# A change to a kernel

A Trainium2 kernel in raw Bass. Each change is traced through the code before it is run; then its result is given, and at the end why.

## The inputs

From the reference program:

~~~python
D_MODEL = 1024
BATCH = 1
SEQ = 256
DEPTH = 2
CHUNK = 64
PLE_DIM = 256
EPS = 1e-6
NEG_INF = -1e30
RET_HEADS = 4
RET_QK_DIM = 64
RET_V_DIM = 128
RET_ROPE_THETA = 10000.0
CA_HEADS = 8
CA_HEAD_DIM = 64
CA_BACK_CHUNKS = 8
CA_MAX_REL = 128
SW_Q_HEADS = 16
SW_KV_HEADS = 2
SW_HEAD_DIM = 64
SW_WINDOW = 128
SW_BACK_CHUNKS = SW_WINDOW // CHUNK - 1
ROPE_THETA = 500000.0
ROPE_DIM = SW_HEAD_DIM // 4
MOE_GROUPS = 4
MOE_EXPERTS_PER_GROUP = 4
MOE_TOP_K = 2
MOE_D_FF = 512
N_EVEN = (DEPTH + 1) // 2
N_ODD = DEPTH // 2
EVEN_IN_WIDTH = 2 * RET_HEADS * RET_QK_DIM + 2 * RET_HEADS * RET_V_DIM + 3 * CA_HEADS * CA_HEAD_DIM
EVEN_MIX_WIDTH = RET_HEADS * RET_V_DIM + CA_HEADS * CA_HEAD_DIM
ODD_IN_WIDTH = (SW_Q_HEADS + 2 * SW_KV_HEADS) * SW_HEAD_DIM
ODD_MIX_WIDTH = SW_Q_HEADS * SW_HEAD_DIM
kernel_name = "hybrid_streaming_retention_chunkattn_swa_hmoe"
~~~

The reference program's inputs, by name, type and shape:

~~~text
x: float32 [1, 256, 1024]
p: float32 [2, 1, 256, 256]
norm_mix: float32 [2, 1024]
norm_ffn: float32 [2, 1024]
norm_ple: float32 [2, 1024]
final_norm: float32 [1024]
even_w_in: float32 [1, 1024, 3072]
even_ret_gn: float32 [1, 512]
even_rel_bias: float32 [1, 8, 257]
even_w_out: float32 [1, 1024, 1024]
odd_w_qkv: float32 [1, 1024, 1280]
odd_b_qkv: float32 [1, 1280]
odd_sinks: float32 [1, 16]
odd_w_out: float32 [1, 1024, 1024]
odd_b_out: float32 [1, 1024]
moe_w_group: float32 [2, 1024, 4]
moe_b_group: float32 [2, 4]
moe_w_router: float32 [2, 1024, 4, 4]
moe_b_router: float32 [2, 4, 4]
moe_w_gate: float32 [2, 4, 4, 1024, 512]
moe_w_up: float32 [2, 4, 4, 1024, 512]
moe_w_down: float32 [2, 4, 4, 512, 1024]
ple_w_proj: float32 [2, 256, 1024]
ple_w_gate: float32 [2, 1024, 1024]
~~~

## The kernel

This version passes the check below. Parts that the changes do not touch are left out, as marked.

~~~python
from contextlib import ExitStack
import numpy as np
import concourse.bass as bass
from concourse import mybir
F32 = mybir.dt.float32
F32R = mybir.dt.float32r
I32 = mybir.dt.int32
ALU = mybir.AluOpType
ACT = mybir.ActivationFunctionType
AX = mybir.AxisListType
P = 128
D = 1024
KD = D // P
SEQ = 256
TT = SEQ // P
EPS = 1e-6
NEG = -1e30
CHUNK = 64
# ... lines 19 to 25 left out
G, E = 4, 4
NE = G * E
# ... lines 28 to 31 left out
SLOTS = 2 * SEQ
LAST = SLOTS - BLK
# ... lines 34 to 38 left out
U_GATE0, U_HALVES0, U_QKV, U_OUT1 = 60, 62, 63, 65
# ... lines 40 to 47 left out
def place_units():
    slot, before, landed, second = {}, {}, {}, {}
    last, firsts, seconds = {}, [0] * NSLOT, [0] * NSLOT
    def place(n, s):
        slot[n], before[n] = s, last.get(s)
        last[s] = n
        firsts[s] += 32 if n in (U_OUT1, U_OUT1 + 1) else 16
# ... lines 55 to 62 left out
    for u0, after, slots in ((U_MOE0, U_GATE0, BETWEEN_SLOTS), (U_MOE1, U_GATE1, END_SLOTS)):
        for q, n in enumerate(n for n in expert_units(u0) if n not in OUTSIDE):
            place(n, MOE_SLOTS[q % NSLOT])
        for n, s in enumerate(slots):
            place(after + n, s)
# ... lines 68 to 75 stand in the diff
    c[:, C_ID:C_ID + P] = np.eye(P)
    c[:, C_LOW:C_LOW + P] = i[:, None] < i[None, :]
    c[:, C_ONE:C_ONE + P] = 1.0
    first = i < CHUNK
    c[:, C_M0:C_M0 + P] = np.where(first[:, None] & ~first[None, :], NEG, 0.0)
    c[:, C_LESS:C_LESS + 16] = (np.arange(4)[None, :] < np.arange(4)[:, None]).reshape(16)
    def rotary(dim, theta):
        half = dim // 2
        inv = np.float32(theta) ** (-np.arange(half, dtype=np.float32) / np.float32(half))
        ang = (np.arange(SEQ, dtype=np.float32)[:, None] * inv[None, :]).astype(np.float32)
        co, si = np.cos(ang), np.sin(ang)
        tile = lambda a: a.reshape(TT, P, dim).transpose(1, 0, 2).reshape(P, TT * dim)
        return tile(np.concatenate([co, co], 1)), tile(np.concatenate([-si, si], 1))
    c[:, C_COSR:C_COSR + 128], c[:, C_SINR:C_SINR + 128] = rotary(64, 10000.0)
# ... lines 90 to 95 stand in the diff
        g = 1.0 - 2.0 ** (-5.0 - h)
        seen = (q // CHUNK)[None, :] >= (i // CHUNK)[:, None]
        dec[:, n] = np.where(seen, g ** np.abs(q[None, :] - i[:, None]), 0.0) * HD ** -0.5
    return c, dec.reshape(P, RH * SEQ).astype(np.float32)
# ... lines 100 to 125 left out
def build(nc, x, p, norm_mix, norm_ffn, norm_ple, final_norm, even_w_in, even_ret_gn, even_rel_bias, even_w_out,
# ... lines 127 to 131 left out
    with ExitStack() as ctx:
        def sb(name, shape, dt=F32):
            return ctx.enter_context(nc.sbuf_tensor(name, shape, dt))
        named = {}
        def sem(name):
            if name not in named:
                named[name] = ctx.enter_context(nc.semaphore(name))
            return named[name]
        W = sb("weights", [P, NSLOT, UN])
        H = sb("residual", [P, TT, D])
        XB = sb("normalised", [P, 2 * TT * D])
# ... lines 143 to 149 stand in the diff
        NSK = sb("minus_sinks", [P, SH])[:, :]
        HALF = sb("minus_half", [P, 8])
        RT = sb("router_temps", [P, 480])
        TBL = sb("block_table", [1, 17 + 2 * MAXOV], I32)
# ... lines 154 to 157 left out
        SROW = sb("token_slots", [P, 2, SEQ])[:, :, :]
        WROW = sb("token_gates", [P, 2, SEQ])[:, :, :]
        YS = sb("expert_outputs", [P, 2, FF], F32R)
        ACTO = sb("hidden_turned_odd", [P, KF, BLK])[:, :, :]
        ACTT = (sb("hidden_turned", [P, KF, BLK])[:, :, :], ACTO)
        SPREAD = sb("spread_gates", [P, 2 * SEQ])[:, :]
        PTMP = SPREAD[:, 0:SEQ]
        PT2 = sb("scatter_onehots", [P, 2, SEQ], F32R)
        TH, US = (sb(name, [P, 256])[:, :] for name in ("gate_tanh", "hidden"))
        AG = C[:, C_COSR:C_COSR + 256]
        PHT = sb("gather_onehots", [P, TT, SLOTS], F32R)
        with nc.sbuf_tensor("ple_weights_first", [P, D], F32) as WP0:
            pass
        XE = sb("expert_rows", [P, 2, KD, BLK])
        XO = XE[:, 0, :, :]
        XD = sb("weights_rest", [P, 2 * D])
        WP1 = XD[:, D:2 * D]
# ... lines 175 to 180 stand in the diff
        B = [ctx.enter_context(nc.psum_tensor(f"bank{n}", [P, 512], F32)) for n in range(8)]
        XT = XB[:, TT * D:2 * TT * D].rearrange("p (k s) -> p k s", k=KD)
        ident = C[:, C_ID:C_ID + P]
        def ar(a, b):
            return AR[:, a:b]
        SCR = W[:, 6:8, :].rearrange("p n u -> p (n u)")
        AQT = ar(0, 1024).rearrange("p (c s) -> p c s", c=4)
        AKT = ar(1024, 2048).rearrange("p (c s) -> p c s", c=4)
        AV = ar(2048, 3072).rearrange("p (t n) -> p t n", t=TT)
        RT4 = ar(3072, 4096).rearrange("p (c s) -> p c s", c=4)
        RVV = ar(4096, 5120).rearrange("p (t n) -> p t n", t=TT)
        GATE = ar(5120, 6144).rearrange("p (t n) -> p t n", t=TT)
# ... lines 193 to 195 left out
        STG = [XB[:, n * 1024:(n + 1) * 1024].rearrange("p (t n) -> p t n", t=TT) for n in range(2)]
# ... lines 197 to 206 left out
        BNS = RT[:, 0:48].rearrange("p (t h n) -> p t h n", t=TT, h=RH)
        BNA = RT[:, 48:64].rearrange("p (t h n) -> p t h n", t=TT, h=RH)
        BNE = RT[:, 64:72]
        BNR = RT[:, 72:80]
        HR0 = RT[:, 180:182]
        QR0 = RT[:, 182:184]
        RSTD_ROW = RT[:, 184:440]
        Q1 = ar(5120, 7168).rearrange("p (t n) -> p t n", t=TT)
        Q1T = ar(0, 2048).rearrange("p (c s) -> p c s", c=8)
        KV = ar(2048, 2560).rearrange("p (t n) -> p t n", t=TT)
        KDUP = ar(2560, 3072).rearrange("p (t g r n) -> p t g r n", t=TT, g=SKV, r=2)
        RB1 = ar(3072, 3648).rearrange("p (t h n) -> p t h n", t=TT, h=SH + SKV)
        VM = ar(3648, 3776)
        BQ = ar(3840, 5120)
        BO = ar(3840, 4864)
        K1T = ar(7168, 7680).rearrange("p (g s) -> p g s", g=SKV)
        K1M = ar(7680, 7936).rearrange("p (g s) -> p g s", g=SKV)
        SC1 = [XB[:, 512 * n:512 * n + 512] for n in range(2)]
        PT1 = [ar(5120 + 512 * n, 5632 + 512 * n) for n in range(2)]
        JUNK = XB[:, 1024:2048]
# ... lines 227 to 232 stand in the diff
        PINT = ar(6656, 7168).rearrange("p (k s) -> p k s", k=2)
        PIN = ar(6144, 6656).rearrange("p (t n) -> p t n", t=TT)
        WPL = (WP0[:, :], WP1)
        SIDE = ((XB[:, 0:512], XB[:, 512:1024]), (ar(6144, 6656), XB[:, 3584:4096]))
        THG = ar(0, 2048).rearrange("p (t n) -> p t n", t=TT)
        FW = ar(4096, 5120)
# ... lines 239 to 244 stand in the diff
            return bank[:, :].rearrange("p (k s) -> p k s", k=4)
        def h_done(event, t):
            return 4 * event + 2 * t + 2
        def unit(n):
            return W[:, SLOT[n], :]
        def used(n):
# ... lines 251 to 262 left out
            if n < U_OUT1:
                return "qkv_ready", 5 + n - U_QKV
            return "out1_ready", 3 + n - U_OUT1
# ... lines 266 to 278 left out
        def _(sp):
# ... lines 280 to 288 left out
            def cols(n, w, a, width=512):
# ... lines 290 to 299 left out
            def load(srcs, e, m, dst, done):
                s = srcs[m][e]
                if m < 2:
                    sp.dma_start(dst, s.rearrange("(p k) f -> p (k f)", p=P)).then_inc(done, 16)
                else:
                    sp.dma_start(dst.rearrange("p (j n) -> p j n", j=2), s.rearrange("(j p c) d -> p j (c d)", j=2, c=2))\
                        .then_inc(done, 16)
            def experts(l, u0):
                srcs = (wg_d, wu_d, wd_d)
                def load_half(e, m, n, half, done):
# ... lines 310 to 314 left out
                    sp.dma_start(dst, src).then_inc(done, 16)
                def half_reusable(n, half):
                    m = BEFORE[n]
                    before = [(l0, *divmod(m - u, 3)) for l0, u in ((0, U_MOE0), (1, U_MOE1))
# ... lines 319 to 322 left out
                    else:
                        l0, e0, m0 = before[0]
                        done = ("y_halves", "y_ready") if m0 == 2 else ("gate_up_halves", "gate_up_ready")
                        sp.wait_ge(sem(done[half]), NE * l0 + e0 + 1)
# ... lines 327 to 338 left out
                for e in range(NE):
                    if e == 3:
# ... lines 341 to 343 left out
                        sp.dma_start(side_product[l, :, 0, :], XB[:, 0:D]).then_inc(sem("side_first_stored"), 16)
# ... lines 345 to 391 left out
            for quarter in range(4):
                if quarter == 2:
                    sp.dma_start(H[:, 1, :], x[0, P:SEQ, :]).then_inc(sem("x1_landed"), 16)
# ... lines 395 to 397 left out
            sp.dma_start(C[:, P:], const[:, P:]).then_inc(sem("const_landed"), 16)
# ... lines 399 to 416 left out
            paired_rows(U_OUT1, odd_w_out[0], 0)
            paired_rows(U_OUT1 + 1, odd_w_out[0], 512)
# ... lines 419 to 421 left out
            sp.dma_start(out[0, tok(0), :], OUTB[:, 0, :]).then_inc(sem("stored"), 16)
            sp.wait_ge(sem("out_ready"), 2)
            sp.dma_start(out[0, tok(1), 512:D], OUTB[:, 1, 512:D]).then_inc(sem("stored"), 16)
            sp.wait_ge(sem("stored"), 48)
        @block.gpsimd
        def _(pool):
# ... lines 428 to 430 left out
            def power(kn):
                for t in range(TT):
                    pool.wait_ge(sem("ms_ready"), 2 * kn + t + 1)
                    pool.tensor_tensor(rstd(kn, t), ST[:, kn, 2 + t:3 + t], HALF[:, 0:1], ALU.pow)\
# ... lines 435 to 446 left out
            for l in range(2):
                pool.dma_start(WR[:, l, :, 0:4], moe_w_group[l].rearrange("(p k) g -> p k g", p=P)).then_inc(small, 16)
                pool.dma_start(WR[:, l, :, 4:20],
                               moe_w_router[l].rearrange("(p k) g e -> p k (g e)", p=P)).then_inc(small, 16)
                pool.dma_start(BR[:, l, 0:4], bcast(moe_b_group[l:l + 1, :])).then_inc(small, 16)
                pool.dma_start(BR[:, l, 4:20], bcast(moe_b_router[l:l + 1].rearrange("l g e -> l (g e)")))\
                    .then_inc(small, 16)
            pool.dma_start(SK[:, :], bcast(odd_sinks)).then_inc(small, 16)
            pool.wait_ge(sem("bias_moved"), 16)
            pool.dma_start(BIAS, toeplitz(skewed)).then_inc(sem("bias_moved"), 16)
            def side_rows(l):
# ... lines 458 to 464 stand in the diff
                          allow_small_or_imprecise_dtypes=True).then_inc(sem("iota_ready"), 1)
                pool.wait_ge(sem("moe_ready"), 2 * (l + 1))
                if l == 0:
# ... lines 468 to 485 left out
        def _(pe):
            def transposes(kn, t, banks):
# ... lines 488 to 491 left out
                for half in range(2):
                    for kk in range(4):
                        mm = pe.transpose(B[banks[half]][:, tok(kk)], H[:, t, 4 * half + kk:D:KD], ident)
                    mm.then_inc(sem("hT_ready"), 1)
# ... lines 496 to 513 stand in the diff
                for k in range(2 * quarter, 2 * quarter + 2):
                    mm = pe.matmul(B[0][:, :], XT[:, k, tok(0)], w[:, k, :], start=(k == 0), stop=(k == KD - 1))
                return mm
            def in_unit(u, t):
# ... lines 518 to 522 left out
            def turned_unit(u, pair):
# ... lines 524 to 527 left out
                w = unit(U_IN + u).rearrange("p (k n) -> p k n", k=KD)
                for c in range(2):
                    for k in range(KD):
                        mm = pe.matmul(B[2 * (u % 2) + pair][:, c * SEQ:(c + 1) * SEQ], w[:, k, tok(2 * pair + c)],
                                       XT[:, k, :], start=(k == 0), stop=(k == KD - 1))
                mm.then_inc(sem("in_ready"), 1)
            def rstd_row():
                for t in range(TT):
                    mm = pe.matmul(B[4][:, tok(t)], rstd(0, t).to_broadcast([P, P]), ident, start=True, stop=True)
                mm.then_inc(sem("rqk_turned"), 1)
            def turn(src, banks, name):
                for c in range(4):
                    for t in range(TT):
                        mm = pe.transpose(B[banks[c // 2]][:, (c % 2) * SEQ + t * P:(c % 2) * SEQ + (t + 1) * P],
# ... lines 542 to 544 left out
            def turn_rows(src, t, bank, name):
                for c in range(4):
                    mm = pe.transpose(B[bank][:, tok(c)], src[:, t, c * P:(c + 1) * P], ident)
# ... lines 548 to 669 left out
            project_rows(U_OUT0 + 1, 0, 1, "out0_ready")
            mixed0(1)
            def experts(l, u0):
                kn, out, done = 3 * l + 1, (U_OUT0, U_OUT1)[l], f"out{l}_ready"
# ... lines 674 to 682 stand in the diff
                        for t in range(TT):
                            mm = pe.transpose(B[1][:, k * SEQ + t * P:k * SEQ + (t + 1) * P], PIN[:, t, k * P:(k + 1) * P], ident)
                    mm.then_inc(sem("pT_ready"), 1)
                def side_part(t, half, k):
                    mm = pe.matmul(B[4 + 2 * t + half][:, :], PINT[:, k, tok(t)], WPL[k][:, half * 512:(half + 1) * 512],
                                   start=(k == 0), stop=(k == 1))
                    if k == 1:
                        mm.then_inc(sem("side_ready"), 1)
                if l == 0:
                    project_rows(out, 1, 2, done)
# ... lines 693 to 722 stand in the diff
                def gathered(group, t):
                    if group == 0:
                        pe.wait_ge(sem("onehots_ready"), 2 * l + t + 1)
                    if group == 0 or t == 1:
                        pe.wait_ge(sem("hs_low"), 3 * l + 1 + t * (group + 1))
                    for k in range(4 * group, 4 * group + 4):
                        if group == 1 and t == 0:
                            pe.wait_ge(sem("side_copied"), 4 * l + k - 3)
                        for part in range(2):
                            mm = pe.matmul(B[k][:, :], HSP[part][:, t, k:D:KD], PH[:, t, :], start=(t + part == 0),
# ... lines 733 to 735 left out
                def spread():
# ... lines 737 to 739 left out
                    for c in range(4):
                        pe.matmul(B[6][:, tok(c)], RT[:, 404 + c:405 + c].to_broadcast([P, P]), ident, start=True, stop=True)
                    for c in range(4):
                        mm = pe.matmul(B[7][:, tok(c)], RT[:, 86 + c:87 + c].to_broadcast([P, P]), ident, start=True, stop=True)
                    mm.then_inc(sem("srow_ready"), 1)
                def gate_up(bank, rows, slots, second, halves, parts=(0, 1)):
                    for k in range(4 * parts[0], 4 * parts[-1] + 4):
                        if k == KD // 2:
                            second()
                        for j in range(2):
                            a = k * FF + j * (FF // 2)
                            mm = pe.matmul(bank[j * BLK:(j + 1) * BLK, :].rearrange("p (m f) -> p m f", m=2), rows[:, k, :],
                                           W[:, slots, a:a + FF // 2], start=(k == 0), stop=(k == KD - 1))
                        if k == KD // 2 - 1 and halves is not None:
# ... lines 754 to 861 left out
                    n = u0 + 3 * e
                    pe.wait_ge(sem("xe_ready"), NE * l + e + 1)
                    gate_up(B[gu_bank(e)], XE[:, e], pair(n), lambda: wait_second(n, n + 1), None, (1,))\
                        .then_inc(sem("gate_up_ready"), 1)
# ... lines 866 to 873 stand in the diff
                first_rows(0)
                gathered(1, 1)
                first_rows(1)
                other_rows(0)
# ... lines 878 to 883 left out
                with pe.If(novf > 0):
                    pe.wait_ge(sem("ys_low_ready"), NE * (l + 1))
                    pe.drain().then_inc(ov_sem(l, "used"), 1)
                    with pe.Fori(0, novf) as b:
                        pe.wait_ge(ov_sem(l, "landed"), b * 48 + 48)
                        ov_wait(pe, l, b, "rows")
                        gate_up(B[4], XO, slice(0, 2), lambda: None, None).then_inc(ov_sem(l, "products"), 1)
# ... lines 891 to 903 left out
            def ple(l, gate, halves):
                kn = 3 * l + 2
                def gate_part(n, t, half):
                    pe.wait_ge(sem("xT_by_act" if half else "xT_by_dve"), 2 * kn + t + 1)
                    project_part(gate + n, t, gate_bank(t, n), half, "pg_ready")
# ... lines 909 to 1034 left out
        def _(act):
# ... lines 1036 to 1043 left out
            def xt_evac(kn, t, bank):
                act.wait_ge(sem("hT_ready"), 2 * (2 * kn + t) + 2)
                for kk in range(4):
                    i = act.activation(XT[:, 4 + kk, tok(t)], B[bank][:, tok(kk)], ACT.Copy, scale=NW[:, kn, 4 + kk:5 + kk])
                i.then_inc(sem("xT_by_act"), 1)
# ... lines 1049 to 1062 left out
            def in_evac(u):
                act.wait_ge(sem("rstd_ready"), 2)
                act.wait_ge(sem("in_ready"), 2 * u + 2)
                act.activation(dst[u][:, 1, :], B[2 * (u % 2) + 1][:, :], ACT.Copy, scale=rstd(0, 1)).then_inc(sem("in_by_act"), 1)
# ... lines 1067 to 1086 left out
            def mix_evac0(t):
                act.wait_ge(sem("pv0_ready"), 2 + 4 * t)
                copy(XT[:, 4:8, tok(t)], quad(B[7])).then_inc(sem("mix0T_by_act"), 1)
# ... lines 1090 to 1112 left out
            def experts(l, u0):
                kn = 3 * l + 1
                for t in range(TT):
                    squares(kn, t)
                    xt_evac(kn, t, 5 + 2 * t)
                    act.wait_ge(sem(f"out{l}_ready"), 3)
                    act.wait_ge(sem("rstd_ready"), 2 * kn + t + 1)
                    act.activation(HSP[0][:, t, :], H[:, t, :], ACT.Copy, scale=rstd(kn, t)).then_inc(sem("hs_high"), 1)
# ... lines 1121 to 1127 left out
                def rows(e, off=None, part=slice(0, KD), done="xe_ready"):
# ... lines 1129 to 1132 left out
                    copy(XE[:, e % 2, part], XS[:, part, bass.ds(off, BLK)]).then_inc(sem(done), 1)
# ... lines 1134 to 1143 left out
                for half in range(2):
# ... lines 1145 to 1150 left out
                    if half == 0:
                        act.wait_ge(sem("g_below_max"), l + 1)
                        act.activation(RT[:, 20:28], RT[:, 20:28], ACT.Exp).then_inc(sem("g_exp"), 1)
                        act.wait_ge(sem("second_below_first"), l + 1)
                        act.activation(RT[:, 84:86], RT[:, 84:86], ACT.Exp).then_inc(sem("second_exp"), 1)
# ... lines 1156 to 1193 left out
            def gate_tanh(l, t, half):
                act.wait_ge(sem("rstd_ready"), 2 * (3 * l + 2) + t + 1)
                act.wait_ge(sem("pg_ready"), 4 * l + 2 * t + half + 1)
                act.activation(THG[:, t, half * 512:(half + 1) * 512], B[gate_bank(t, half)][:, :], ACT.Tanh,
                               scale=rstd(3 * l + 2, t)).then_inc(sem("pg_tanh"), 1)
# ... lines 1199 to 1209 left out
            def q_evac(t, bank):
                act.wait_ge(sem("q1_turned"), 2 * t + 2)
                copy(Q1T[:, 4:8, tok(t)], quad(B[bank])).then_inc(sem("q1T_by_act"), 1)
# ... lines 1213 to 1228 left out
            def mix_evac(t):
                act.wait_ge(sem("pv1_ready"), 4 * t + 4)
                copy(XT[:, 1:KD:2, tok(t)], quad(B[1 + 6 * t])).then_inc(sem("mix1T_by_act"), 1)
# ... lines 1232 to 1269 left out
            act.activation(OUTB[:, 1, 0:512], OUTB[:, 1, 0:512], ACT.Copy, scale=rstd(6, 1)).then_inc(sem("out_by_act"), 1)
            act.wait_ge(sem("out_by_act"), 1)
            act.dma_start(out[0, tok(1), 0:512], OUTB[:, 1, 0:512]).then_inc(sem("stored"), 16)
        @block.vector
        def _(dve):
            steps = [0]
            def then(ins):
                steps[0] += 1
                ins.then_inc(sem("dve_steps"), 1)
                dve.wait_ge(sem("dve_steps"), steps[0])
            def mean_square(kn, t):
                times = 4.0 if kn in (2, 5) else 1.0
                dve.wait_ge(sem("squares_ready"), 2 * kn + t + 1)
                dve.tensor_scalar(ST[:, kn, 2 + t:3 + t], ST[:, kn, t:t + 1], times / D, times * EPS, ALU.mult, ALU.add)\
                    .then_inc(sem("ms_ready"), 1)
            def xt_evac(kn, t, bank):
                dve.wait_ge(sem("hT_ready"), 2 * (2 * kn + t) + 1)
                dve.tensor_tensor(XT[:, 0:4, tok(t)], quad(B[bank]), NW[:, kn, 0:4].unsqueeze(2).to_broadcast([P, 4, P]),
                                  ALU.mult).then_inc(sem("xT_by_dve"), 1)
            def add_rows(t, half, bank):
                hh = H[:, t, half * 512:(half + 1) * 512]
                dve.tensor_tensor(hh, hh, B[bank][:, :], ALU.add).then_inc(sem("h_updates"), 1)
# ... lines 1292 to 1295 left out
            dve.tensor_scalar(ident, PT0[0][:, 0:P], 0.0, None, ALU.is_equal).then_inc(sem("start_set"), 1)
            dve.wait_ge(sem("first_norm_landed"), 16)
            for t in range(TT):
                xt_evac(0, t, 4 + 2 * t)
                if t == 0:
                    dve.wait_ge(sem("rel_moved"), 16)
                    dve.tensor_copy(REL[:, 384 + 127:384 + REL_W], REL[:, 256:0:-1]).then_inc(sem("start_set"), 1)
                    dve.tensor_copy(REL[:, 384:384 + 127], REL[:, 256:257].to_broadcast([CH, 127])).then_inc(sem("start_set"), 1)
                mean_square(0, t)
            dve.wait_ge(sem("const_landed"), 16)
# ... lines 1306 to 1311 stand in the diff
                dve.wait_ge(sem("in_ready"), 7 + pair)
                dve.wait_ge(sem("rqk_turned"), 3)
                dve.tensor_tensor(AKT[:, 2 * pair:2 * pair + 2, :], B[2 + pair][:, :].rearrange("p (c s) -> p c s", c=2),
                                  RSTD_ROW[:, :].unsqueeze(1).to_broadcast([P, 2, SEQ]), ALU.mult)\
                    .then_inc(sem("in_by_dve"), 1)
            def in_evac(u):
                dve.wait_ge(sem("in_ready"), 2 * u + 1)
                dve.tensor_scalar(dst[u][:, 0, :], B[2 * (u % 2)][:, :], rstd(0, 0), None, ALU.mult).then_inc(sem("in_by_dve"), 1)
            def scale0(g):
# ... lines 1321 to 1331 left out
                dve.tensor_reduce(SM[:, t, h0:h0 + 2 * nh - 1:2], sc, AX.X, ALU.max, negate=True)\
                    .then_inc(sem("max0_ready"), 1)
            def normalise0(g):
# ... lines 1335 to 1341 left out
                dve.tensor_tensor(sc, sc, sums.unsqueeze(2).to_broadcast([P, nh, 512 // nh]), ALU.mult)\
                    .then_inc(sem("p0_scaled"), 1)
            def rotate(t):
                cosr = C[:, C_COSR + 64 * t:C_COSR + 64 * t + 64].unsqueeze(1).to_broadcast([P, 8, 64])
                sinr = C[:, C_SINR + 64 * t:C_SINR + 64 * t + 64]
# ... lines 1347 to 1350 left out
                dve.tensor_tensor(tmp[:, :, 0:32], raw[:, :, 32:64], sinr[:, 0:32].unsqueeze(1).to_broadcast([P, 8, 32]),
                                  ALU.mult)
                then(dve.tensor_tensor(tmp[:, :, 32:64], raw[:, :, 0:32],
                                       sinr[:, 32:64].unsqueeze(1).to_broadcast([P, 8, 32]), ALU.mult))
# ... lines 1355 to 1403 left out
            for t in range(TT):
                for h in range(RH):
                    c = slice(h * RV, (h + 1) * RV)
                    i = dve.tensor_scalar(RET[:, t, c], B[6 + t][:, c], BNA[:, t, h, 0:1], BNR[:, 4 * t + h:4 * t + h + 1],
                                          ALU.subtract, ALU.mult)
# ... lines 1409 to 1412 left out
            then(dve.tensor_tensor(BIAS[:, :, 128:256], BIAS[:, :, 128:256],
                                   C[:, C_M0:C_M0 + P].unsqueeze(1).to_broadcast([P, CH, P]), ALU.add))
# ... lines 1415 to 1431 left out
            def experts(l, u0):
                kn = 3 * l + 1
                def rows_low(t, a=0, b=KD):
                    cols = lambda ap: ap.rearrange("p (m k) -> p m k", k=KD)[:, :, a:b]
                    dve.wait_ge(sem("hs_high"), 2 * l + t + 1)
# ... lines 1437 to 1510 stand in the diff
                def rows_evac(k):
                    dve.wait_ge(sem("rows_ready"), 8 * l + k + 1)
                    dve.tensor_scalar(XS[:, k, :], B[k][:, :], NW[:, kn, k:k + 1], None, ALU.mult).then_inc(sem("rows_by_dve"), 1)
# ... lines 1514 to 1516 left out
                then(dve.tensor_reduce(GX, LG, AX.X, ALU.max))
                dve.tensor_tensor(GB, LG, wide(GX, 4), ALU.subtract).then_inc(sem("g_below_max"), 1)
                then(dve.tensor_tensor(SLT, O1, LE, ALU.mult))
                then(dve.tensor_reduce(M1, SLT, AX.X, ALU.add))
                then(dve.tensor_tensor(SLT, O2, LE, ALU.mult))
                then(dve.tensor_reduce(M2, SLT, AX.X, ALU.add))
                dve.tensor_tensor(SEC, M2, M1, ALU.subtract).then_inc(sem("second_below_first"), 1)
                dve.wait_ge(sem("g_exp"), l + 1)
                then(dve.tensor_reduce(GS, GB, AX.X, ALU.add))
# ... lines 1526 to 1531 left out
                def row_slots(oc, start, first, end, valid, tmp):
                    then(dve.tensor_scalar(oc, start, C[:, C_PM:C_PM + 1], None, ALU.add))
                    dve.tensor_tensor(valid, oc, first, ALU.is_ge)
                    then(dve.tensor_tensor(tmp, oc, end, ALU.is_lt))
                    then(dve.tensor_tensor(valid, valid, tmp, ALU.mult))
                    then(dve.scalar_tensor_tensor(out=oc, in0=oc, scalar=1.0, in1=valid, op0=ALU.add, op1=ALU.mult))
                    then(dve.tensor_scalar(oc, oc, 1.0, None, ALU.subtract))
                row_slots(OC, OFW, OFF, CI, MK, MK2)
                def hidden_turned(par, done):
                    dve.tensor_copy(ACTT[par].rearrange("p f s -> p (f s)"), B[6][:, 0:KF * BLK]).then_inc(done, 1)
                def stepped(ins, done):
                    if done is None:
                        then(ins)
                    else:
                        ins.then_inc(done[0], 1)
                        dve.wait_ge(done[0], done[1])
                def slot_gates(par, col, spread=None, gates=None):
                    stepped(dve.scalar_tensor_tensor(out=SPREAD, in0=SROW.rearrange("p c s -> p (c s)"), scalar=col,
                                                     in1=WROW.rearrange("p c s -> p (c s)"), op0=ALU.is_equal, op1=ALU.mult),
                            spread)
                    stepped(dve.tensor_reduce(GATES[:, par:par + 1], SPREAD, AX.X, ALU.add), gates)
                def onehots(par, col, done, first=None):
                    stepped(dve.tensor_scalar(PTMP, SROW[:, 0, :], col, None, ALU.is_equal), first)
                    dve.scalar_tensor_tensor(out=PT2[:, par, :], in0=SROW[:, 1, :], scalar=col, in1=PTMP,
                                             op0=ALU.is_equal, op1=ALU.add).then_inc(done, 1)
                def hidden_rows(par, gu, done):
                    dve.scalar_tensor_tensor(out=US, in0=AG, scalar=GATES[:, par:par + 1], in1=gu[:, 256:512],
                                             op0=ALU.mult, op1=ALU.mult).then_inc(done, 1)
                def low_part(bank, par, done):
                    dve.tensor_tensor(PHT[:, par, :], bank[:, :], YS[:, par, :].bitcast(F32), ALU.subtract).then_inc(done, 1)
# ... lines 1562 to 1591 left out
                        slot_gates((e + 1) % 2, OC[:, e + 1:e + 2])
                for e in range(6):
                    step(e)
                blocks = IOTA16[:, 0:MAXOV].unsqueeze(2).to_broadcast([P, MAXOV, NE])
# ... lines 1596 to 1601 stand in the diff
                                                  op0=ALU.is_gt, op1=ALU.add))
                then(dve.tensor_tensor_scan(NI, ones, NBK, 0.0, ALU.mult, ALU.add))
                then(dve.tensor_tensor(NBK, NI, NBK, ALU.subtract))
                then(dve.tensor_tensor(valid, blocks, wide_e(NBK), ALU.is_ge))
                then(dve.tensor_tensor(grid, blocks, wide_e(NI), ALU.is_lt))
                then(dve.tensor_tensor(valid, valid, grid, ALU.mult))
                then(dve.tensor_tensor(grid, valid, experts, ALU.mult))
                then(dve.tensor_reduce(OVE, grid, AX.X, ALU.add))
                then(dve.tensor_tensor(grid, valid, wide_e(CI), ALU.mult))
                then(dve.tensor_reduce(OVR, grid, AX.X, ALU.add))
                then(dve.tensor_tensor(grid, blocks, wide_e(NBK), ALU.subtract))
                then(dve.scalar_tensor_tensor(out=grid, in0=grid, scalar=float(BLK), in1=wide_e(OFF),
                                              op0=ALU.mult, op1=ALU.add))
                then(dve.tensor_tensor(grid, grid, valid, ALU.mult))
                then(dve.tensor_reduce(OVO, grid, AX.X, ALU.add))
                then(dve.tensor_scalar(OVO, OVO, float(BLK), None, ALU.add))
                then(dve.tensor_scalar(OVW, OVO, float(LAST), None, ALU.min))
                dve.tensor_copy(TBL[0:1, 16:17], NI[one, NE - 1:NE])
                dve.tensor_copy(TBL[0:1, 17:17 + MAXOV], OVW[one])
                dve.tensor_copy(TBL[0:1, 17 + MAXOV:17 + 2 * MAXOV], OVE[one]).then_inc(sem("table_ready"), 1)
# ... lines 1622 to 1676 left out
            def qkv_add(t, m):
                bank, width = ((4, 5, 0), (6, 7, 1))[t][m], (512, 512, 256)[m]
# ... lines 1679 to 1702 left out
            def turned_q(t, bank):
                dve.wait_ge(sem("q1_turned"), 2 * t + 1)
                dve.tensor_copy(Q1T[:, 0:4, tok(t)], quad(B[bank])).then_inc(sem("q1T_by_dve"), 1)
            def turned_k(t, bank):
# ... lines 1707 to 1710 left out
                dve.tensor_copy(K1T[:, :, tok(t)], kt).then_inc(sem("k1T_copied"), 1)
# ... lines 1712 to 1736 left out
            def mix_evac(t):
                dve.wait_ge(sem("pv1_ready"), 4 * t + 3)
                dve.tensor_copy(XT[:, 0:KD:2, tok(t)], quad(B[6 * t])).then_inc(sem("mix1T_by_dve"), 1)
# ... lines 1740 to 1817 left out
            dve.tensor_scalar(OUTB[:, 1, 512:768], OUTB[:, 1, 512:768], rstd(6, 1), None, ALU.mult).then_inc(sem("out_ready"), 1)
# ... lines 1819 to 1837 left out
~~~

## The check

Each version is built for the chip and then run in the instruction-level simulator with its race detector on. The run must end, and the outputs must be finite and agree with the reference within bounds. A version can fail by a data race, a semaphore race, a deadlock, NaN or inf, wrong values, a read of memory that it has not written, or a refusal by the build. The simulator fills memory that was never written with NaN and refuses most reads of bytes that still belong to an earlier tile.

## Change 1, to the kernel above

~~~diff
--- before.py
+++ after.py
@@ -68,8 +68,8 @@
     return slot, before, landed, second
 SLOT, BEFORE, LANDED, SECOND = place_units()
 C_ID, C_LOW, C_ONE, C_M0, C_LESS = 0, 128, 256, 384, 512
-C_COSR, C_SINR, C_COSO, C_SINO, C_REV, C_PM = 528, 656, 784, 816, 848, 852
-C_N = 853
+C_COSR, C_SINR, C_COSO, C_SINO, C_REV, C_PM, C_SEL = 528, 656, 784, 816, 848, 852, 853
+C_N = 873
 def constants():
     c = np.zeros((P, C_N), np.float32)
     i = np.arange(P)
@@ -90,6 +90,7 @@
     c[:, C_COSO:C_COSO + 32], c[:, C_SINO:C_SINO + 32] = rotary(ROT, 500000.0)
     c[:, C_REV:C_REV + 4] = [4, 3, 2, 1]
     c[:, C_PM] = i % BLK
+    c[:, C_SEL:C_SEL + 20] = (i % 32)[:, None] == np.arange(20)[None, :]
     dec = np.zeros((P, RH, SEQ), np.float64)
     q = np.arange(SEQ)
     for n, h in enumerate((0, 2, 1, 3)):
@@ -143,7 +144,8 @@
         C = sb("constants", [P, C_N])
         NW = sb("norm_weights", [P, 6, KD])
         GN = sb("ret_gn", [P, 4])
-        WR = sb("router_weights", [P, 2, KD, 20])
+        WRP = sb("router_weights", [P, 2 * KD * 20 + 12])
+        WR = WRP[:, 0:2 * KD * 20].rearrange("p (l k n) -> p l k n", l=2, k=KD)
         BR = sb("router_bias", [P, 2, 20])
         SK = sb("sinks", [P, SH])
         ST = sb("norm_stats", [P, 7, 6])
@@ -175,6 +177,8 @@
         GATES = sb("slot_gates", [P, 2])
         ZERO = sb("zero_column", [P, 1], F32R)
         IOTA16 = RT[:, 0:NE]
+        LSB = RT[:, 184:184 + SEQ]
+        SUMS0, SUMS1 = RT[:, 244:292], RT[:, 292:308]
         LASTSQ, FIRSTSQ = RT[:, 0:1], RT[:, 1:2]
         SM = RT[:, 80:144].rearrange("p (n h) -> p n h", n=4)
         ES = RT[:, 144:176].rearrange("p (t h) -> p t h", t=TT)
@@ -227,6 +231,7 @@
         XS = XB[:, 0:KD * SLOTS].rearrange("p (k s) -> p k s", k=KD)
         IOTA = XB[:, 2048:2048 + SLOTS]
         TMP = XB[:, 2560:3584].rearrange("p (t s) -> p t s", t=TT)
+        COMPARED = [ar(4096 + 160 * t, 4256 + 160 * t).rearrange("p (n i j) -> p n i j", n=G + 1, i=E) for t in range(TT)]
         PH = PHT[:, :, :]
         HSP = [HL[:, part] for part in range(2)]
         GRID = [SPREAD[:, n * 128:(n + 1) * 128] for n in range(2)]
@@ -239,6 +244,8 @@
         OUTB = ar(5120, 7168).rearrange("p (t n) -> p t n", t=TT)
         def rstd(kn, t):
             return ST[:, kn, 4 + t:5 + t]
+        def chosen(t):
+            return RT[:, 101 + 17 * t:117 + 17 * t]
         def tok(t):
             return slice(t * P, (t + 1) * P)
         def quad(bank):
@@ -458,7 +465,7 @@
                 pool.wait_ge(*((sem("ret_turned"), 2), (sem("q1_turned"), 4))[l])
                 pool.dma_start(PIN, p[l, 0].rearrange("(t p) d -> p t d", p=P)).then_inc(sem("p_landed"), 16)
             def experts(l):
-                pool.wait_ge(sem("logits_ready"), l + 1)
+                pool.wait_ge(sem("logit_parts"), 2 * l + 2)
                 pool.iota(IOTA, [[1, SLOTS]], base=0, channel_multiplier=0,
                           allow_small_or_imprecise_dtypes=True).then_inc(sem("iota_ready"), 1)
                 pool.iota(IOTA16, [[1, NE]], base=0, channel_multiplier=0,
@@ -496,18 +503,19 @@
             def xt_ready(kn, t):
                 pe.wait_ge(sem("xT_by_dve"), 2 * kn + t + 1)
                 pe.wait_ge(sem("xT_by_act"), 2 * kn + t + 1)
-            def project_part(n, t, bank, half, done, width=512, first=0):
-                if half == 0:
+            def project_part(n, t, bank, half, done, steps=(0, 4), width=512, first=0):
+                if half == 0 and steps[0] == 0:
                     s, v = landed(n)
                     pe.wait_ge(s, v)
                 w = unit(n)[:, first:first + KD * width].rearrange("p (k n) -> p k n", k=KD)
-                for k in range(half, KD, 2) if n in (U_OUT1, U_OUT1 + 1) else range(4 * half, 4 * half + 4):
+                ks = range(half, KD, 2) if n in (U_OUT1, U_OUT1 + 1) else range(4 * half, 4 * half + 4)
+                for k in ks[steps[0]:steps[1]]:
                     mm = pe.matmul(B[bank][:, 0:width], XT[:, k, tok(t)], w[:, k, :], start=(k == 0), stop=(k == KD - 1))
-                if half == 1:
+                if half == 1 and steps[1] == 4:
                     mm.then_inc(sem(done), 1)
             def project_rows(n, t, bank, done, width=512, first=0):
                 for half in range(2):
-                    project_part(n, t, bank, half, done, width, first)
+                    project_part(n, t, bank, half, done, (0, 4), width, first)
             def first_quarter(quarter):
                 pe.wait_ge(first_unit_landed(quarter), 16)
                 w = unit(U_IN).rearrange("p (k n) -> p k n", k=KD)
@@ -674,9 +682,14 @@
                 def logits(t, half):
                     pe.wait_ge(sem("xT_by_act" if half else "xT_by_dve"), 2 * kn + t + 1)
                     for k in range(4 * half, 4 * half + 4):
-                        mm = pe.matmul(B[0][:, t * 20:(t + 1) * 20], XT[:, k, tok(t)], WR[:, l, k, :],
-                                       start=(k == 0), stop=(k == KD - 1))
-                    return mm
+                        a, q = 20 * (KD * l + k), slice(32 * (k % 4), 32 * (k % 4) + 32)
+                        mm = pe.matmul(B[0][q, tok(t)], WRP[:, a:a + 32], XT[:, k, tok(t)], start=(half == 0), stop=(half == 1))
+                    if half == 1:
+                        mm.then_inc(sem("logit_parts"), 1)
+                def whole_logits(t):
+                    pe.wait_ge(sem("logits_moved"), 2 * l + t + 1)
+                    pe.matmul(B[0][:, SEQ + 20 * t:SEQ + 20 * t + 20], LSB[:, tok(t)], C[:, C_SEL:C_SEL + 20],
+                              start=True, stop=True).then_inc(sem("logits_ready"), 1)
                 def side_turned():
                     pe.wait_ge(sem("p_landed"), 16 * (l + 1))
                     for k in range(2):
@@ -693,30 +706,37 @@
                 transposes(kn, 0, (4, 5))
                 if l == 0:
                     project_part(out + 1, 1, 3, 0, done)
-                side_turned()
-                if l == 0:
                     pe.wait_ge(sem("small_landed"), 15 * 16)
+                    pe.wait_ge(sem("start_set"), 7)
+                else:
+                    side_turned()
                 logits(0, 0)
                 logits(0, 1)
-                project_part(out + 1, 1, 3, 1, done)
+                if l == 0:
+                    side_turned()
+                project_part(out + 1, 1, 3, 1, done, (0, 2))
+                whole_logits(0)
+                project_part(out + 1, 1, 3, 1, done, (2, 4))
                 pe.wait_ge(sem("pT_copied"), l + 1)
                 pe.wait_ge(sem("side_weights_landed"), 32 * (l + 1))
                 side_part(0, 0, 0)
                 transposes(kn, 1, (6, 7))
                 side_part(0, 0, 1)
                 logits(1, 0)
-                logits(1, 1).then_inc(sem("logits_ready"), 1)
+                logits(1, 1)
                 side_part(0, 1, 0)
+                whole_logits(1)
+                low, one = C[:, C_LOW:C_LOW + P], C[:, C_ONE:C_ONE + P]
+                pe.wait_ge(sem("chosen"), 3 * l + 1)
+                pe.matmul(B[1][:, 0:3 * NE], one, SUMS0, start=True, stop=False)
+                pe.matmul(B[1][:, 0:NE], low, chosen(0), start=False, stop=False)
                 side_part(0, 1, 1)
                 side_part(1, 0, 0)
-                pe.wait_ge(sem("chosen"), l + 1)
-                M = RT[:, 100:132].rearrange("p (t e) -> p t e", t=TT)
-                low, one = C[:, C_LOW:C_LOW + P], C[:, C_ONE:C_ONE + P]
-                pe.matmul(B[2][:, 0:NE], one, M[:, 0, :], start=True, stop=False)
-                pe.matmul(B[2][:, 0:NE], one, M[:, 1, :], start=False, stop=True).then_inc(sem("counts_ready"), 1)
-                pe.matmul(B[1][:, 0:NE], low, M[:, 0, :], start=True, stop=True)
-                pe.matmul(B[1][:, NE:2 * NE], one, M[:, 0, :], start=True, stop=False)
-                pe.matmul(B[1][:, NE:2 * NE], low, M[:, 1, :], start=False, stop=True).then_inc(sem("ranks_ready"), 1)
+                pe.wait_ge(sem("chosen"), 3 * l + 2)
+                pe.matmul(B[1][:, NE:2 * NE], low, chosen(1), start=False, stop=False)
+                pe.wait_ge(sem("chosen"), 3 * l + 3)
+                pe.matmul(B[1][:, 0:3 * NE].rearrange("p (n e) -> p n e", n=3), one,
+                          SUMS1.unsqueeze(1).to_broadcast([P, 3, NE]), start=False, stop=True).then_inc(sem("ranks_ready"), 1)
                 side_part(1, 0, 1)
                 side_part(1, 1, 0)
                 side_part(1, 1, 1)
@@ -866,8 +886,6 @@
                 gathered(0, 0)
                 gathered(0, 1)
                 gathered(1, 0)
-                if l == 0:
-                    pe.wait_ge(sem("start_set"), 6)
                 pe.wait_ge(sem("rows_by_act"), 4 * l + 2)
                 pe.wait_ge(sem("rows_by_dve"), 4 * l + 2)
                 open_sums(0)
@@ -1306,6 +1324,7 @@
             dve.wait_ge(sem("rstd_ready"), 2)
             dve.tensor_scalar(QR0, ST[:, 0, 4:6], HD ** -0.5, None, ALU.mult)
             dve.tensor_scalar(HR0, ST[:, 0, 4:6], 0.5, None, ALU.mult).then_inc(sem("start_set"), 1)
+            dve.memset(WRP[:, 2 * KD * 20:], 0.0).then_inc(sem("start_set"), 1)
             dve.tensor_scalar(ZERO[:, :], C[:, C_ONE:C_ONE + 1], 0.0, None, ALU.mult).then_inc(sem("start_set"), 1)
             dst = {0: STG[0], 1: RVV, 4: AV}
             def keys_evac(pair):
@@ -1437,74 +1456,90 @@
                     dve.scalar_tensor_tensor(out=cols(HSP[1][:, t, :]), in0=cols(H[:, t, :]), scalar=rstd(kn, t),
                                              in1=cols(HSP[0][:, t, :].bitcast(F32)), op0=ALU.mult, op1=ALU.subtract)\
                         .then_inc(sem("hs_low"), 1)
-                for t in range(TT):
-                    for half in range(2):
-                        if l == 0 or t == 1:
-                            dve.wait_ge(sem(f"out{l}_ready"), 2 * t + half + 1)
-                            add_rows(t, half, 2 * t + half)
-                    mean_square(kn, t)
-                    xt_evac(kn, t, 4 + 2 * t)
-                    rows_low(t, 0, KD if t == 0 else 4)
+                def logits_moved(t):
+                    dve.wait_ge(sem("logit_parts"), 2 * l + t + 1)
+                    dve.tensor_copy(LSB[:, tok(t)], B[0][:, tok(t)]).then_inc(sem("logits_moved"), 1)
+                def add_out(t, half):
+                    dve.wait_ge(sem(f"out{l}_ready"), 2 * t + half + 1)
+                    add_rows(t, half, 2 * t + half)
                 t3 = lambda a, n: RT[:, a:a + 2 * n].rearrange("p (t n) -> p t n", t=TT)
                 wide = lambda ap, n: ap.to_broadcast([P, TT, n])
                 LGE = t3(140, 20)
                 LG, LE = LGE[:, :, 0:4], LGE[:, :, 4:20]
                 GB, GX, GS, GOH = t3(20, 4), t3(36, 1), t3(38, 1), t3(40, 4)
                 M1, M2, SEC, W1, W2, GWT = t3(56, 1), t3(90, 1), t3(84, 1), t3(86, 1), t3(88, 1), t3(92, 1)
-                M = t3(100, NE)
-                O1, O2, ORD, SLT = t3(180, NE), t3(212, NE), t3(244, NE), t3(276, NE)
-                SLT2 = t3(148 + 300, NE)
-                ABOVE, SAME = XB[:, 2560:2720], XB[:, 2720:2880]
+                O1, O2, SLT = t3(180, NE), t3(212, NE), t3(276, NE)
                 CNT, NBK, CI, NI, OFF = (RT[:, 308 + 16 * n:324 + 16 * n] for n in range(5))
                 S1, S2 = t3(404, 1), t3(406, 1)
                 OC, OFW = RT[:, 408:424], RT[:, 424:440]
                 OVE, OVR, OVO, OVW, OC2 = (RT[:, 440 + 8 * n:448 + 8 * n] for n in range(5))
                 MK, MK2 = RT[:, 180:196], RT[:, 196:212]
-                dve.wait_ge(sem("logits_ready"), l + 1)
-                for t in range(TT):
+                ones = C[:, C_ONE:C_ONE + NE]
+                less = C[:, C_LESS:C_LESS + 16].rearrange("p (i j) -> p i j", i=E).unsqueeze(1).to_broadcast([P, G + 1, E, E])
+                def ranked(t):
+                    dve.wait_ge(sem("logits_ready"), 2 * l + t + 1)
                     dve.wait_ge(sem("rstd_ready"), 2 * kn + t + 1)
-                    i = dve.scalar_tensor_tensor(out=LGE[:, t, :], in0=B[0][:, t * 20:(t + 1) * 20], scalar=rstd(kn, t),
-                                                 in1=BR[:, l, :], op0=ALU.mult, op1=ALU.add)
-                then(i)
-                four = lambda a: a.rearrange("p (n i j) -> p n i j", i=E, j=E)
-                le = LGE.rearrange("p t (g e) -> p t g e", e=E)
-                for t in range(TT):
-                    one, other = le[:, t].unsqueeze(3).to_broadcast([P, G + 1, E, E]), le[:, t].unsqueeze(2).to_broadcast([P, G + 1, E, E])
-                    dve.tensor_tensor(four(ABOVE)[:, 5 * t:5 * t + 5], other, one, ALU.is_gt)
-                    i = dve.tensor_tensor(four(SAME)[:, 5 * t:5 * t + 5], other, one, ALU.is_equal)
-                then(i)
-                less = C[:, C_LESS:C_LESS + 16].unsqueeze(1).to_broadcast([P, TT * (G + 1), 16])
-                then(dve.tensor_tensor(SAME.rearrange("p (n m) -> p n m", m=16), SAME.rearrange("p (n m) -> p n m", m=16),
-                                       less, ALU.mult))
-                then(dve.tensor_tensor(ABOVE, ABOVE, SAME, ALU.add))
-                then(dve.tensor_reduce(RT[:, 324:364], ABOVE.rearrange("p (n j) -> p n j", j=E), AX.X, ALU.add))
-                rank = RT[:, 324:364].rearrange("p (t g e) -> p t g e", t=TT, g=G + 1)
-                then(dve.tensor_scalar(GOH, rank[:, :, 0, :], 0.0, None, ALU.is_equal))
-                in_group = GOH.unsqueeze(3).to_broadcast([P, TT, G, E])
-                def picked(a, limit, op):
-                    return dve.scalar_tensor_tensor(out=RT[:, a:a + 32].rearrange("p (t g e) -> p t g e", t=TT, g=G),
-                                                    in0=rank[:, :, 1:, :], scalar=limit, in1=in_group, op0=op, op1=ALU.mult)
-                picked(100, 2.0, ALU.is_lt).then_inc(sem("chosen"), 1)
-                picked(180, 0.0, ALU.is_equal)
-                then(picked(212, 1.0, ALU.is_equal))
-                dve.wait_ge(sem("counts_ready"), l + 1)
-                then(dve.tensor_copy(CNT, B[2][:, 0:NE]))
-                ones = C[:, C_ONE:C_ONE + NE]
-                then(dve.tensor_tensor_scan(CI, ones, CNT, 0.0, ALU.mult, ALU.add))
-                then(dve.tensor_tensor(OFF, CI, CNT, ALU.subtract))
+                    then(dve.scalar_tensor_tensor(out=LGE[:, t, :], in0=B[0][:, SEQ + 20 * t:SEQ + 20 * t + 20], scalar=rstd(kn, t),
+                                                  in1=BR[:, l, :], op0=ALU.mult, op1=ALU.add))
+                    le = LGE[:, t].rearrange("p (g e) -> p g e", e=E)
+                    this, other = le.unsqueeze(3).to_broadcast([P, G + 1, E, E]), le.unsqueeze(2).to_broadcast([P, G + 1, E, E])
+                    above, same = COMPARED[t][:, :, :, 0:E], COMPARED[t][:, :, :, E:2 * E]
+                    then(dve.tensor_tensor(same, other, this, ALU.is_equal))
+                    dve.tensor_tensor(above, other, this, ALU.is_gt)
+                    then(dve.tensor_tensor(same, same, less, ALU.mult))
+                    rank = RT[:, 324 + 20 * t:344 + 20 * t]
+                    then(dve.tensor_reduce(rank, COMPARED[t].rearrange("p n i j -> p (n i) j"), AX.X, ALU.add))
+                    rank = rank.rearrange("p (g e) -> p g e", g=G + 1)
+                    then(dve.tensor_scalar(GOH[:, t], rank[:, 0, :], 0.0, None, ALU.is_equal))
+                    in_group = GOH[:, t].unsqueeze(2).to_broadcast([P, G, E])
+                    def picked(out, limit, op):
+                        return dve.scalar_tensor_tensor(out=out.rearrange("p (g e) -> p g e", g=G), in0=rank[:, 1:, :], scalar=limit,
+                                                        in1=in_group, op0=op, op1=ALU.mult)
+                    before = SUMS0[:, 0:NE] if t == 0 else SUMS1
+                    i = picked(chosen(t), 2.0, ALU.is_lt)
+                    if t == 0:
+                        then(i)
+                        then(dve.tensor_tensor_scan(before, ones, RT[:, 100:116], 0.0, ALU.mult, ALU.add))
+                        dve.tensor_copy(SUMS0[:, 2 * NE:3 * NE], before)
+                        dve.tensor_tensor(SUMS0[:, NE:2 * NE], before, chosen(0), ALU.add).then_inc(sem("chosen"), 1)
+                    else:
+                        i.then_inc(sem("chosen"), 1)
+                        dve.wait_ge(sem("chosen"), 3 * l + 2)
+                        dve.tensor_tensor_scan(before, ones, RT[:, 117:133], 0.0, ALU.mult, ALU.add).then_inc(sem("chosen"), 1)
+                    picked(O1[:, t], 0.0, ALU.is_equal)
+                    i = picked(O2[:, t], 1.0, ALU.is_equal)
+                    if t == 1:
+                        then(i)
+                dve.memset(RT[:, 100:118:17], 0.0)
+                if l == 0:
+                    add_out(0, 0)
+                    add_out(0, 1)
+                mean_square(kn, 0)
+                xt_evac(kn, 0, 4)
+                rows_low(0)
+                logits_moved(0)
+                add_out(1, 0)
+                ranked(0)
+                add_out(1, 1)
+                mean_square(kn, 1)
+                xt_evac(kn, 1, 6)
+                logits_moved(1)
+                rows_low(1, 0, 4)
+                ranked(1)
                 dve.wait_ge(sem("ranks_ready"), l + 1)
-                then(dve.tensor_tensor(SLT, B[1][:, 0:32].rearrange("p (t e) -> p t e", t=TT),
-                                       OFF.unsqueeze(1).to_broadcast([P, TT, NE]), ALU.add))
-                dve.tensor_tensor(ORD, O1, SLT, ALU.mult)
-                then(dve.tensor_tensor(SLT2, O2, SLT, ALU.mult))
-                dve.tensor_reduce(S1, ORD, AX.X, ALU.add)
-                then(dve.tensor_reduce(S2, SLT2, AX.X, ALU.add))
+                slots = B[1][:, 0:2 * NE].rearrange("p (t e) -> p t e", t=TT).unsqueeze(1).to_broadcast([P, 2, TT, NE])
+                both = lambda a: RT[:, a:a + 64].rearrange("p (r t e) -> p r t e", r=2, t=TT)
+                then(dve.tensor_tensor(both(244), both(180), slots, ALU.mult))
+                then(dve.tensor_reduce(RT[:, 404:408], RT[:, 244:308].rearrange("p (n e) -> p n e", n=4), AX.X, ALU.add))
                 dve.wait_ge(sem("iota_ready"), 2 * (l + 1))
                 for t in range(TT):
                     then(dve.tensor_scalar(TMP[:, t, :], IOTA, S2[:, t, :], None, ALU.is_equal))
                     dve.scalar_tensor_tensor(out=PH[:, t, :], in0=IOTA, scalar=S1[:, t, :], in1=TMP[:, t, :],
                                              op0=ALU.is_equal, op1=ALU.add).then_inc(sem("onehots_ready"), 1)
                 one = slice(0, 1)
+                then(dve.tensor_copy(OFF, B[1][:, 2 * NE:3 * NE]))
+                dve.tensor_copy(CI[:, 0:NE - 1], B[1][:, 2 * NE + 1:3 * NE])
+                dve.memset(CI[:, NE - 1:NE], float(SLOTS))
                 then(dve.tensor_scalar(OFW, OFF, float(LAST), None, ALU.min))
                 dve.tensor_copy(TBL[0:1, 0:NE], OFW[one]).then_inc(sem("table_ready"), 1)
                 rows_low(1, 4, KD)
@@ -1596,6 +1631,7 @@
                 experts = IOTA16.unsqueeze(1).to_broadcast([P, MAXOV, NE])
                 valid, grid = (g.rearrange("p (b e) -> p b e", b=MAXOV) for g in GRID)
                 wide_e = lambda a: a.unsqueeze(1).to_broadcast([P, MAXOV, NE])
+                then(dve.tensor_tensor(CNT, CI, OFF, ALU.subtract))
                 then(dve.tensor_scalar(NBK, CNT, float(BLK), None, ALU.is_gt))
                 for n in range(2, SEQ // BLK):
                     then(dve.scalar_tensor_tensor(out=NBK, in0=CNT, scalar=float(n * BLK), in1=NBK,
~~~

### Trace

1. Hunks in order.
 - Constants: C_SEL added at 853, C_N becomes 873, with a 20-column selector on i % 32.
 - Router weights: WRP is [P, 332]; WR becomes a view of its first 320 columns.
 - RT views: LSB 184:440, SUMS0 244:292, SUMS1 292:308.
 - COMPARED: AR 4096:4416. chosen(t): RT 101:117 and 118:134.
 - Pool: the iota wait becomes logit_parts 2l+2.
 - PE: project_part gets `steps`; logits become 32-row products in B[0] quadrants; whole_logits is new.
 - PE: counts, ranks and offsets now all go to B[1][:, 0:48]; B[2] and counts_ready are dropped.
 - PE: the start_set wait moves earlier and becomes 7.
 - DVE: memset of WRP 320:332 with a start_set increment; a reordered expert prologue; OFF and CI copied from B[1] after the one-hots; CNT recomputed late.

2. WRP bounds and filling. a = 20*(8l+k): 0 for the first, 140 at l=0, k=7, and 300 at l=1, k=7; 300+32 = 332, the tensor's end. Columns 0:320 come from the small DMAs (`small_landed` 15*16) and 320:332 from the memset. The printed start_set increments before HR0, and HR0 itself, keep their places. The old wait was 6 and one increment is added, so 7 also covers ZERO, whose separate wait was removed. PE waits for both at l=0 before logits(0,0). Closed.

3. Quadrant accumulation. k=0..3 each start quadrant k with `start=(half == 0)`; k=4..7 add to the same quadrants. Could whole_logits(0), which starts in the same bank, wipe an open group? logits(0,1) is issued before it and logits(1,0) after it, and the Trainium skill's PSUM page says first_mm clears bits and not data, so t=0's 20 results at 256:276 survive. Output starts 0/32/64/96 are legal column tiles. Rows 20:31 of each quadrant hold finite neighbour products, and C_SEL multiplies them by zero.

4. B[0] collisions. logits_moved(0) reads after logit_parts, and PE writes B[0] next in whole_logits(0), after logits_moved. ranked(0) reads 256:276; logits(1,0) waits for xT_by_dve 2kn+2, which DVE increments in xt_evac(kn, 1), later than ranked(0) in its own stream. Ordered.

5. RT overlaps. LSB t=0 is 184:312. ranked(0) writes O1, O2 and SUMS0 there only after logits_ready 2l+1, which whole_logits(0) increments once it has read LSB. logits_moved(1) writes 312:440 and overwrites rank 324:344 after t=0's `picked` calls, behind its wait for logit_parts 2l+2, which PE raises only after xT_by_dve 2kn+2 from xt_evac(kn, 1); SUMS0 at 244:292 is untouched. ranked(1) waits for logits_ready 2l+2. Columns 100 and 117 are zeroed once per layer, and both scans read an exclusive prefix (100:116 and 117:133). Sound.

6. Arithmetic in B[1]. The first matmul starts 0:48 with [before0, before0+chosen0, before0]. The low products add ranks at 0:16 and 16:32, and SUMS1 is added to all three blocks. Slots are therefore offset plus rank, and 32:48 is the offset. Bank 1's earlier content, the turned p, has been consumed by `pT_copied` l+1. The chosen waits 3l+1, 3l+2 and 3l+3 match three increments per layer. No circular wait appears: DVE needs only logits(0), whole_logits(0) and the row projections before xt_evac(kn, 1).

7. COMPARED in AR 4096:4416. Each t has 5*4*8 = 160 columns, matching the rearrange. RVV used the range in layer 0, and BO and FW cover it in layer 1. The FW load itself is in left-out lines, so this stays open and carries no verdict.

8. Readers of B[1] after ranks_ready. DVE's order is: `ranks_ready`, product with `slots`, reduce, `iota_ready`, one-hots for t=0 with `.then_inc(sem("onehots_ready"), 1)`, one-hots for t=1 with the same increment. Only afterwards come `then(dve.tensor_copy(OFF, B[1][:, 2 * NE:3 * NE]))` and `dve.tensor_copy(CI[:, 0:NE - 1], B[1][:, 2 * NE + 1:3 * NE])`. Does anything keep PE off bank 1 until then?

9. The next writer is `gathered(0, 0)`. It waits for onehots_ready 2l+1, which is 1 in layer 0, and hs_low 3l+1, also 1. rows_low(0) met the second long before. Then k=0 writes all of B[0], and k=1 runs `pe.matmul(B[k][:, :], ...)` into all 512 columns of B[1], starting at t=0, part=0. Columns 32:48, the offsets, are overwritten with gathered rows.

10. Could another wait hold it? At the moment onehots_ready reaches 1, DVE still has two 512-column ops for t=1 and then the OFF copy. gathered(0, 1) waits for onehots 2 and hs_low 2, but B[1] is already written by then, and even onehots 2 precedes the OFF copy. The `side_copied` wait is only for group 1. The printed gathered body has no wait on table_ready and, in group 0, none on any event after the OFF read; the lines left out before the call cannot be seen.
 The old code copied B[2] into CNT and read B[1] for the slots before any onehots increment, so there the same semaphore did release both banks. Now it releases bank 1 two reads too early.

11. Effects. DVE reads B[1] while PE writes it: same bytes, bank and quadrants. That is an unordered access and a PSUM bank collision. The one-hots for t=1 give PE time to overwrite first, so OFF would take gathered activations, and OFW, the block table and CNT would follow. Wrong values or a bad register offset would come after the race.

12. Remaining operands. The 3x16 zero-step moving operand of the SUMS1 matmul stays inside RT. `tensor_copy` from PSUM and CI's memset of its last column are legal. The shapes of C and WRP grow by 80+48 = 128 bytes per partition; some allocations are left out, so the total cannot be formed.

13. Weighing. The B[1] reads of OFF and CI after onehots_ready have no ordering against gathered(0, 0)'s write of B[1] in the printed lines, and this is met in layer 0 on any schedule. Wrong values would follow but be reported later. The forecast is a data race on PSUM bank 1; the main doubt is an unseen PE wait ahead of gathered.

Verdict before the run: it fails with a data race (chance of passing: 6 in 100).

### Result

The version failed with a data race.

~~~text
PsumBankConflict: PSUM bank conflict (core 0): DVE READ(bank1) and the earlier PE WRITE(bank1) both use PSUM bank 1, partitions 0-31, and nothing orders them: the earlier instruction is PE instruction #342 and engine DVE is only synchronized with PE instructions through #336.
Prior Instruction I-1088 :  PE Matmult out=[dt.float32@bank1_set:[[512, 128], [1, 512]]] in=[dt.float32r@gather_onehots_set:[[1024, 128], [1, 512]], dt.float32r@rows_split_set+1:[[4096, 128], [8, 128]]] start_tensor_calc=True stop_tensor_calc=False tile_size=(128, 128) tile_position=(0, 0) 
Current Instruction I-4818 : DVE TensorCopy out=[dt.float32@router_temps_set+372:[[480, 128], [1, 16]]] in=[dt.float32@bank1_set+32:[[512, 128], [1, 16]]]  update:S[dve_steps]++1
~~~

## Trying a fix

Steps 8 to 11 found this fault. The earlier PE Matmult into bank1 is `gathered(0, 0)`; the DVE TensorCopy from bank1+32 into router_temps+372 is the `OFF` copy. Both late reads, `OFF` and `CI`, must precede the first `onehots_ready` increment, which already releases the bank.

~~~diff
--- before.py
+++ after.py
@@ -1528,4 +1528,7 @@
                 ranked(1)
                 dve.wait_ge(sem("ranks_ready"), l + 1)
+                then(dve.tensor_copy(OFF, B[1][:, 2 * NE:3 * NE]))
+                dve.tensor_copy(CI[:, 0:NE - 1], B[1][:, 2 * NE + 1:3 * NE])
+                dve.memset(CI[:, NE - 1:NE], float(SLOTS))
                 slots = B[1][:, 0:2 * NE].rearrange("p (t e) -> p t e", t=TT).unsqueeze(1).to_broadcast([P, 2, TT, NE])
                 both = lambda a: RT[:, a:a + 64].rearrange("p (r t e) -> p r t e", r=2, t=TT)
@@ -1538,7 +1541,4 @@
                                              op0=ALU.is_equal, op1=ALU.add).then_inc(sem("onehots_ready"), 1)
                 one = slice(0, 1)
-                then(dve.tensor_copy(OFF, B[1][:, 2 * NE:3 * NE]))
-                dve.tensor_copy(CI[:, 0:NE - 1], B[1][:, 2 * NE + 1:3 * NE])
-                dve.memset(CI[:, NE - 1:NE], float(SLOTS))
                 then(dve.tensor_scalar(OFW, OFF, float(LAST), None, ALU.min))
                 dve.tensor_copy(TBL[0:1, 0:NE], OFW[one]).then_inc(sem("table_ready"), 1)
~~~

All DVE reads of bank 1 now follow `ranks_ready` and precede the first `onehots_ready` increment, so the gather is ordered after them. `OFF` at 372:388 and `CI` at 340:356 miss O1, O2, the products and S1, S2; the rank columns under `CI` were consumed before. `dve_steps` keeps its count. The main remaining risk is a later fault hidden so far, likely the load of `FW` over `COMPARED` in layer 1, which is left out. Chance of passing: 80 in 100.

The patched version passed the check.

The run confirms the new order of the copies; the patched version was not run on a chip. The patch cures the fault. Three small DVE instructions now precede the one-hots. "must precede" is too strong, since a PE wait on `table_ready` before `gathered(0, 0)` would order it too. "All DVE reads of bank 1" is false: `rows_evac` reads `B[k]` later. The `FW` load was a guess at left-out lines.

## Why change 1 failed

Every read of what a PSUM bank still holds has to be ordered before another engine's next write of the same bank and quadrant, for instance by coming before an increment on a compute instruction of the reading engine that the writer's engine waits for. Before the change, `CNT` and the slots were read before either one-hot increment, so `onehots_ready` released both banks. The Trainium skill's PSUM page says engines are not arbitrated on one bank and quadrant: on a chip an overlap raises `PSUM_COLLISION` with wrong reads, and a late read takes gathered rows as offsets (not run).

The trace in hindsight. Steps 8 to 10 decided it, and they hold. Step 6 has a false clause: "DVE needs only logits(0), whole_logits(0) and the row projections before xt_evac(kn, 1)" leaves out, among others, `rstd_ready` in `ranked` and `hs_high` in `rows_low`, both on DVE before that point; its conclusion of no circular wait is unaffected, and the patched version ran to the end. Step 10 rested on unseen PE lines before `gathered(0, 0)`; the result shows they hold no adequate wait. Step 7 stayed open on the left-out load of `FW`; the patched version keeps `COMPARED` and passed. The wrong values of step 11 were never observed.

To carry over. When a result moves into a PSUM bank that a later matmul overwrites, list every read of that result and check that each carries or comes before some increment on a compute instruction or a drain of the reading engine that PE waits for, directly or through other waits, ahead of that matmul.
